# A change to a kernel

A Trainium2 kernel in raw Bass. Each change is traced through the code before it is run; then its result is given, and at the end why.

## The inputs

From the reference program:

~~~python
D_MODEL = 1024
BATCH = 1
SEQ = 512
DEPTH = 2
N_MIXERS = 2
N_SSD_LAYERS = (DEPTH + 1) // 2
N_HGRN_LAYERS = DEPTH // 2
SSD_EXPAND = 2
SSD_D_INNER = SSD_EXPAND * D_MODEL
SSD_HEAD_DIM = 64
SSD_N_HEADS = SSD_D_INNER // SSD_HEAD_DIM
SSD_N_GROUPS = 4
SSD_HEADS_PER_GROUP = SSD_N_HEADS // SSD_N_GROUPS
SSD_D_STATE = 128
SSD_CONV_WIDTH = 4
SSD_CHUNK = 128
SSD_BC_DIM = SSD_N_GROUPS * SSD_D_STATE
SSD_CONV_DIM = SSD_D_INNER + 2 * SSD_BC_DIM
SSD_IN_DIM = SSD_D_INNER + SSD_CONV_DIM + SSD_N_HEADS
HGRN_EXPAND = 128
HGRN_N_HEADS = D_MODEL // HGRN_EXPAND
HGRN_HEAD_V = D_MODEL // HGRN_N_HEADS
HGRN_CHUNK = 64
HGRN_IN_DIM = 4 * D_MODEL
D_FF = 4 * D_MODEL
PLE_DIM = 256
DEEPNORM_ALPHA = (2.0 * DEPTH) ** 0.25
DEEPNORM_BETA = (8.0 * DEPTH) ** -0.25
LN_EPS = 1e-5
RMS_EPS = 1e-5
DEPTH_2 = 1
N_MEM = 256
MIX_WIDTH = D_MODEL
MEM_HEADS = 4
MEM_WIDTH = MIX_WIDTH // 4
MEM_HEAD_DIM = MEM_WIDTH // MEM_HEADS
MAIN_WIDTH = MIX_WIDTH - MEM_WIDTH
MLA_HEADS = 12
def setup_inputs(seed=0):
    out = dict(first_inputs(seed))
    for name, value in second_inputs(seed + 1).items():
        if name != "x":
            out[name + "_2"] = value
    return out
def setup_inputs(seed=0):
    import zlib
    import numpy as np
    out = dict(_drawn_inputs(seed))
    spreads = {}
    factors = {'ssd_conv_b': 6.378,
     'ssd_d': 8.0,
     'ssd_norm_w': 8.0,
     'hgrn_norm_w': 8.0,
     'norm_g_l0_2': 8.0,
     'q_norm_g_l0_2': 8.0,
     'kv_norm_g_l0_2': 8.0,
     'mem_norm_g_l0_2': 8.0,
     'final_norm_g_2': 2.785}
    for name, (base, spread) in spreads.items():
        noise = np.random.default_rng([zlib.crc32(name.encode()), seed]).standard_normal(out[name].shape)
        drawn = base * np.exp(spread * noise) if base else spread * noise
        out[name] = __import__('jax').numpy.asarray(drawn.astype(out[name].dtype))
    for name, factor in factors.items():
        out[name] = (out[name] * factor).astype(out[name].dtype)
    return out
~~~

## The kernel

This version passes the check below. Parts that the changes do not touch are left out, as marked.

~~~python
from contextlib import ExitStack
import numpy as np
import concourse.bass as bass
from concourse import mybir
ALU = mybir.AluOpType
ACT = mybir.ActivationFunctionType
AX = mybir.AxisListType
F32 = mybir.dt.float32
I32 = mybir.dt.int32
F32R = mybir.dt.float32r
ds = bass.ds
P = 128
T = 512
NT = T // P
# ... lines 15 to 18 left out
DEPTH = 2
# ... lines 20 to 27 left out
KP = PLE // P
S_IN = 2 * D
S_HEADS, S_P, S_GROUPS, S_N = 32, 64, 4, 128
S_HPG = S_HEADS // S_GROUPS
# ... lines 32 to 34 left out
DT_ROW = P - S_HEADS
# ... lines 36 to 54 left out
C_ID, C_TRI, C_ONE, C_MASK = 0, P, 2 * P, 3 * P
C_FREQ = C_MASK + (LEVELS + 1) * P
C_ALL = C_FREQ + HR
# ... lines 58 to 68 left out
def shape_constants():
    c = np.zeros((P, C_ALL), np.float32)
    r = np.arange(P)
    c[:, C_ID:C_ID + P] = np.eye(P)
# ... lines 73 to 83 left out
        self.before = [0] * 8
        self.table = {}
    def stage(self, stage, uses, turns=1):
        per = [0] * 8
        for name, b in uses:
            self.table[stage, name] = (b, self.before[b] + per[b], b)
            per[b] += 1
        for name, b in uses:
            bank, first, _ = self.table[stage, name]
            self.table[stage, name] = (bank, first, per[bank])
        for b in range(8):
            self.before[b] += per[b] * turns
    def at(self, stage, name, i=0):
# ... lines 97 to 100 left out
def build(nc, x, p, cst, par_a, par_b, w_ssd, w_dt, dt_bias, a_log, d_skip, w_ssd_out, w_hgrn, w_hgrn_out,
          ln_g, ln_b, w_mlp1, w_mlp2, w_gate, w_proj, mem, pos, w_mla, w_uq, w_ukv, w_mem, w_mla_out, fin_g, out):
    with ExitStack() as ctx:
# ... lines 104 to 116 left out
        con = sb("con", [P, C_ALL])
# ... lines 118 to 121 left out
        pT_base = nc.sbuf_base - 4 * DEPTH * KP * T
# ... lines 123 to 128 left out
        psum = ctx.enter_context(nc.psum_tensor("psum", [P, 8, HALF], F32))
        tri = con[:, C_TRI:C_TRI + P]
        ones = con[:, C_ONE:C_ONE + P]
        at = [0]
        def carve(*shape):
            n = int(np.prod(shape))
            assert at[0] + n <= ARENA, (at[0], n)
            v = arena[:, at[0]:at[0] + n]
            at[0] += n
            if len(shape) == 2:
                v = v.rearrange("p (a b) -> p a b", a=shape[0])
            if len(shape) == 3:
                v = v.rearrange("p (a b c) -> p a b c", a=shape[0], b=shape[1])
            return v
# ... lines 143 to 154 left out
        assert at[0] == 26112
        CT = carve(T)
        Btok = carve(NT, P)
        CBm = carve(NT, P)
        ybuf = carve(HALF)
        yoff = carve(HALF)
        small = carve(5, S_HEADS)
        dbias, aneg, dskip, dtmp, _ = [small[:, n, :] for n in range(5)]
        dt_all = carve(NT, S_HEADS)
        da = carve(NT, S_HEADS)
        acs = carve(NT, S_HEADS)
        tot = carve(NT, S_HEADS)
        decay_end = carve(NT, S_HEADS)
        ecs = carve(NT, S_HEADS)
        edec = carve(NT, S_HEADS)
        ssq = carve(S_GROUPS, NT)
        srs = carve(2, S_GROUPS, NT)
        sp1, sp2 = [zs[:, 1, n * P:(n + 1) * P].rearrange("p (t h) -> p t h", t=NT) for n in range(2)]
        wdt = xw[:].rearrange("p t d -> p (t d)")[:, 0:KD * P].rearrange("p (k n) -> p k n", k=KD)
# ... lines 174 to 183 left out
        def over(name, base, *shape):
            return nc.alloc_sbuf_tensor_at(name, [P, *shape], F32R, offset=base)
        in_hi, in_lo = over("in_hi", fT_base, KD, T), over("in_lo", res_base, KD, T)
        bc_lo = over("bc_lo", gb_base, KD, 256)
        x_lo, z_lo = over("x_lo", slots_base, KD, HALF), over("z_lo", slots_base + 4 * 4096, KD, HALF)
        rings = [part(f"ring{n}", ring_first + n * KD * 256, KD, 256) for n in range(3)]
# ... lines 190 to 195 stand in the diff
                return z_his[g % 2], z_lo
            first = {"bc": 2 * (g % 2), "x01": 1, "x23": 2 - 2 * (g % 2)}[unit]
            return rings[first], (bc_lo if unit == "bc" else x_lo[:, :, 0:256] if unit == "x01" else x_lo[:, :, 256:512])
        def ssd_split(g, unit, n):
            return g * GROUP_SPLITS + SPLITS[unit] + n + 1
# ... lines 201 to 207 left out
        first_hi, first_lo = over("first_hi", fT_base, KD, HALF), z_lo
# ... lines 209 to 240 left out
        qT_hi, qT_lo = part("qT_hi", 17920, 2, T), over("qT_lo", gb_base + 4 * D, 2, T)
# ... lines 242 to 263 left out
        m_hi = over("m_hi", fT_base, KD, T)
        cqT_hi, cqT_lo = over("cqT_hi", pT_base, KQ, T), over("cqT_lo", gb_base, KQ, T)
        ckvT_hi, ckvT_lo = over("ckvT_hi", fT_base, KKV, T), over("ckvT_lo", fT_base + 4 * KKV * T, KKV, T)
# ... lines 267 to 280 left out
        bank_full = [sem(f"bank_full{b}") for b in range(8)]
        bank_free = [sem(f"bank_free{b}") for b in range(8)]
# ... lines 283 to 293 left out
        out_done = sem("out_done")
        named = {}
        def sig(name):
            if name not in named:
                named[name] = sem(name)
# ... lines 299 to 305 stand in the diff
                        + [(("yt", c), (6, 7, 0, 1)[c]) for c in range(NT) if g] + [(("x", 1), 3), (("acs", 2), 6), (("acs", 3), 7),
                           (("x", 2), 0), ("CB", 4), ("BT", 5), (("xt", 0), 6), (("x", 3), 1), (("acs", 4), 7),
                           (("xt", 1), 5), (("acs", 5), 4), (("z", 0), 2), (("xt", 2), 6), (("acs", 6), 7), (("z", 1), 3),
                           (("xt", 3), 4), (("acs", 7), 5), (("z", 2), 0), (("z", 3), 1), (("st", 0), 6), (("st", 1), 7),
                           (("st", 2), 4), (("yd", 0), 5), (("yd", 1), 6), (("yo", 1), 7), (("yd", 2), 2), (("yo", 2), 4),
                           (("yd", 3), 3), (("yo", 3), 0 if last else 1)])
        def norm_banks(stage, first=4):
# ... lines 313 to 371 left out
        def slot_of(stage, n=0):
# ... lines 373 to 379 left out
        def landed(pe, stage, n=0, i=0, per=0):
            u = unit0[stage] + n
            pe.wait_ge(units_landed[u % 2], LAND * (u // 2 + 1) + i * (LAND * (per // 2)))
        def wait_taken(eng, stage, name, i=0):
            b, n = banks.at(stage, name, i)
            eng.wait_ge(bank_free[b], n + 1)
        def wait_full(eng, stage, name, i=0):
# ... lines 387 to 389 left out
        def wait_filled_before(eng, stage, name, i=0):
# ... lines 391 to 397 left out
        def _(sp):
            def slot_free(stage, n=0, i=0, per=0):
                u = unit0[stage] + n
                if stage in in_parts + ("uq", "ukv") and u - 2 in split_units:
                    sp.wait_ge(low_made, (split_units.index(u - 2) + 1) * KD + i * (per * KD))
                    sp.sem_inc(sig("slot_given"), 1)
                elif stage == "hgrn" and not per:
                    sp.wait_ge(low_made, (split_units.index(u - 2) + 1) * KD)
                    sp.sem_inc(sig("slot_given"), 1)
                elif stage == "hgrn" or stage == "proj1" or stage == "hgrn_out" and n == 0:
                    head = {"hgrn": n, "proj1": H_HEADS, "hgrn_out": H_HEADS + 1}[stage]
                    sp.wait_ge(sig("cols_low"), 3 * (head - 1) + i * (3 * per))
                    sp.sem_inc(sig("slot_given"), 1)
                elif stage == "mla_out":
                    sp.wait_ge(sig(("uq_low", "ukv_low")[n]), (KQ, KKV)[n])
                    sp.sem_inc(sig("slot_given"), 1)
                elif u >= 2:
                    sp.wait_ge(units_begun, u + i * per)
                    sp.sem_inc(sig("slot_given"), 1)
# ... lines 417 to 430 left out
            sp.dma_start(con[:, 0:C_MASK], cst[:, 0:C_MASK]).then_inc(con_in, 16)
# ... lines 432 to 443 left out
            for dst, src in ((dbias, dt_bias), (aneg, a_log), (dskip, d_skip)):
# ... lines 445 to 449 left out
            sp.dma_start(con[:, C_MASK:], cst[:, C_MASK:]).then_inc(sig("masks_in"), 16)
# ... lines 451 to 537 left out
        def _(pe):
            def claim(stage, name, i=0):
                b, n = banks.at(stage, name, i)
                if not isinstance(n, int) or n > 0:
                    pe.wait_ge(bank_free[b], n)
                return b
            def turn(b, cols, src, kp=P, mp=P):
                return pe.transpose(psum[0:mp, b, cols:cols + kp], src, con[0:kp, C_ID:C_ID + kp])
            def turn_rows(stage, src, t, wait_sem, n, hs=range(2)):
                pe.wait_ge(wait_sem, n)
                for h in hs:
                    b = claim(stage, (t, h))
                    for c in range(4):
                        m = turn(b, c * P, src[:, t, (4 * h + c) * P:(4 * h + c + 1) * P])
# ... lines 552 to 571 left out
            for t in range(NT):
                pe.wait_ge(x_in[t], 16)
                for h in range(2):
                    b = claim("start", ("x", t, h))
                    for c in range(4):
                        m = turn(b, c * P, x_rows[:, t, (4 * h + c) * P:(4 * h + c + 1) * P])
# ... lines 578 to 587 left out
            turn(b, 0, s_par[0:A_ROWS, 0, :], A_ROWS).then_inc(bank_full[b], 1)
            b = claim("start", "par_b")
            turn(b, 0, s_par[0:B_ROWS, 1, :], B_ROWS).then_inc(bank_full[b], 1)
            def turn_dt():
                pe.wait_ge(sig("dt_rows"), 1)
                b = claim("dt", "dtt")
                for t in range(NT):
                    m = pe.transpose(psum[:, b, t * S_HEADS:(t + 1) * S_HEADS], dtT[DT_ROW:P, t * P:(t + 1) * P],
                                     con[DT_ROW:P, C_ID + DT_ROW:C_ID + P])
                m.then_inc(bank_full[b], 1)
            def decay_sums():
                pe.wait_ge(sig("da_ready"), 1)
                for name, left in (("acs", tri), ("tot", ones)):
                    b = claim("dt", name)
# ... lines 602 to 607 stand in the diff
                    b = claim(stage, ("yt", c))
                    for k in range(4):
                        m = turn(b, k * P, xr[:, c, k * P:(k + 1) * P])
                    m.then_inc(bank_full[b], 1)
            def ssd_group(g):
# ... lines 613 to 620 left out
                        m = passes(psum[:, b, :], (hi_lo[0][:, k, cols], hi_lo[1][:, k, cols]), (in_hi[:, k, :], in_lo[:, k, :]),
                                   k == 0, k == KD - 1)
                        if name == ("x", 0) and k == 0:
                            m.then_inc(units_begun, 1)
                    m.then_inc(bank_full[b], 1)
# ... lines 626 to 634 stand in the diff
                    for t in range(NT):
                        m = turn(b, t * P, cv[:, (mm_ + 2) % 3, t * P:(t + 1) * P])
                    m.then_inc(bank_full[b], 1)
                def z_tile(t):
                    b = claim(stage, ("z", t))
# ... lines 640 to 647 left out
                    m.then_inc(bank_full[b], 1)
                feature_block("B", "bc", bc_part, 0, True)
                if g == 0:
                    turn_dt()
                feature_block("C", "bc", bc_part, P, False)
                if g == 0:
# ... lines 654 to 660 stand in the diff
                    y_turn(stage, g - 1)
                feature_block(("x", 1), "x01", x01, P, False)
                spread_sums(2)
                spread_sums(3)
                feature_block(("x", 2), "x23", x23, 0, True)
                pe.wait_ge(sig("conv_silu"), g * 6 + 2)
# ... lines 667 to 672 left out
                for t in range(NT):
                    m = turn(b, t * P, BT[:, t * P:(t + 1) * P])
# ... lines 675 to 688 left out
                if g == S_GROUPS - 1:
                    wait_taken(pe, stage, ("z", NT - 1))
                    pe.sem_inc(sig("inputs_used"), 1)
# ... lines 692 to 714 left out
            def turn_p():
                pe.wait_ge(p_in, 16 * DEPTH)
                for i in range(DEPTH):
                    for k in range(KP):
                        b = claim("p_turn", ("p", i, k))
                        for t in range(NT):
                            m = turn(b, t * P, s_p[i][:, t, k * P:(k + 1) * P])
# ... lines 722 to 1006 left out
            def mem_turn(m_):
                pe.wait_ge(sig("mem_normed"), m_ + 1)
                for h in range(2):
                    b = claim("memT", (m_, h))
                    for c in range(4):
                        m = turn(b, c * P, mem_tok[:, m_, (4 * h + c) * P:(4 * h + c + 1) * P])
# ... lines 1013 to 1056 left out
            def lora_turn(stage, name, src, nk, t):
                wait_taken(pe, name, t)
                b = claim(stage, t)
                for c in range(nk):
                    m = turn(b, c * P, src[:, t, c * P:(c + 1) * P])
# ... lines 1062 to 1094 left out
            def turn_head(stage, name, i, par, nth):
                pe.wait_ge(sig("head_rows"), nth + 1)
                for src, n in ((hq, "qt"), (hk, "kt")):
                    b = claim(stage, name(n), i)
                    for t in range(NT):
                        m = turn(b, t * P, src[:, par, t, :], P, QK)
                    m.then_inc(bank_full[b], 1)
            def weigh(stage, name, i, nk, values, next_scores=None, turn_next=None, before=None, beside=None):
                for t in range(NT + 1):
                    if t < NT:
# ... lines 1105 to 1109 left out
                        for c in range(nk):
                            m = turn(b, c * P, prob[:, t % 2, c * P:(c + 1) * P])
# ... lines 1112 to 1159 left out
            def branch_turn(k):
                pe.wait_ge(sig("branch_gated"), heads_in(k))
                b = claim("branchT", k)
                for t in range(NT):
                    m = turn(b, t * P, branch[:, t, k * P:(k + 1) * P])
# ... lines 1165 to 1212 left out
        def _(act):
            def full(stage, name, i=0):
                return wait_full(act, stage, name, i)
            def turned_out(stage, t, gain=None, bias=None, name=lambda t, h: (t, h), half=0):
                b = full(stage, name(t, half))
                if gain is None:
                    act.copy(fT[:, 0:4, t * P:(t + 1) * P], by_block(psum[:, b, :])).then_inc(bank_free[b], 1)
                    return
                for c in range(4):
                    k = 4 * half + c
# ... lines 1223 to 1228 left out
            for t in range(NT):
                for h in range(2):
                    b = full("start", ("x", t, h))
                    act.copy(in_hi[:, 4 * h:4 * h + 4, t * P:(t + 1) * P], by_block(psum[:, b, :])).then_inc(sig("x_high"), 1)
            act.wait_ge(sig("wdt_in"), 16)
            for n in range(4):
                act.copy(wdt_hi[:, 2 * n:2 * n + 2, :], wdt[:, 2 * n:2 * n + 2, :]).then_inc(sig("wdt_high"), 1)
            def ssd_high(g, unit):
                hi = ssd_parts(g, unit)[0]
                if unit == "z":
                    act.wait_ge(units_landed[1], LAND * (g + 1))
                    for k in range(KD):
                        act.copy(hi[:, k, :], as_k(slots[1])[:, k, :]).then_inc(sig("ssd_high"), 1)
# ... lines 1242 to 1248 left out
                for n in range(4):
                    act.copy(hi[:, 2 * n:2 * n + 2, :], raw[:, 2 * n:2 * n + 2, :]).then_inc(sig("ssd_high"), 1)
            ssd_high(0, "bc")
            wait_taken(act, "dt", "dtt")
            act.activation(sp2, sp1, ACT.Abs)
            act.drain()
            act.activation(sp2, sp2, ACT.Exp, scale=-1.0)
            act.drain()
# ... lines 1257 to 1262 stand in the diff
            act.activation(decay_end, decay_end, ACT.Exp)
            act.activation(ecs, acs, ACT.Exp)
            act.activation(edec, tot, ACT.Exp).then_inc(sig("decays"), 1)
            wait_taken(act, "start", "par")
            wait_taken(act, "start", "par_b")
            def y_out(stage, g, c):
                b = full(stage, ("yt", c))
                dst = (yT_a, yT_b)[g // 2][:, 4 * (g % 2):4 * (g % 2) + 4, c * P:(c + 1) * P]
                act.copy(dst, by_block(psum[:, b, :])).then_inc(bank_free[b], 1)
# ... lines 1272 to 1278 left out
            def ssd_group(g):
# ... lines 1280 to 1289 left out
                def exp_diff(j):
                    b = full(stage, ("acs", j))
                    h = g * S_HPG + j
                    for t in range(NT):
                        m = act.activation(Mh[:, j, t * P:(t + 1) * P], psum[:, b, t * P:(t + 1) * P], ACT.Relu, scale=-1.0,
                                           bias=acs[:, t, h:h + 1])
# ... lines 1296 to 1298 left out
                def x_out(m):
                    b = full(stage, ("xt", m))
                    act.copy(xr[:, :, m * P:(m + 1) * P], by_block(psum[:, b, :])).then_inc(bank_free[b], 1)
# ... lines 1302 to 1319 left out
                act.copy(Btok, by_block(psum[:, b, :])).then_inc(bank_free[b], 1)
# ... lines 1321 to 1339 left out
                else:
                    for k in range(KD):
                        out_high(0, k)
                        act.copy(yT_hi[0][:, k, :], yT_a[:, k, :]).then_inc(sig("yT_high"), 1)
# ... lines 1344 to 1351 left out
            for k in range(4):
                act.copy(yT_hi[1][:, k, :], yT_b[:, k, :]).then_inc(sig("yT_high"), 1)
            def y_out_high(c):
                b = full("ssd_out", ("yt", c))
                act.copy(yT_hi[1][:, 4:8, c * P:(c + 1) * P], by_block(psum[:, b, :])).then_inc(sig("yT_high"), 1)
# ... lines 1357 to 1365 left out
            def split_high(stage, n=0, i=0, per=0, follows=True, ks=range(KD)):
                landed(act, stage, n, i, per)
                u = part0[stage] + n
                for k in ks:
                    if follows:
                        act.wait_ge(blocks_begun, (u - 1) * KD + (k + 2) + i * (per * KD))
                    act.copy(w_hi[:, k, :], as_k(slot_of(stage, n))[:, k, :]).then_inc(high_made, 1)
            def input_parts(stage, t):
# ... lines 1374 to 1376 left out
                act.copy(f_hi[:, :, tokens], fT[:, :, tokens]).then_inc(input_high, 1)
# ... lines 1378 to 1380 left out
            def tile_out(stage, t, gain, bias):
                for h in range(2):
                    turned_out(stage, t, gain, bias, half=h)
                input_parts(stage, t)
            def projected(stage, i, j):
                t, h = j // NHALF, j % NHALF
                b = full(stage, (h, t))
                act.copy(pp(i, t)[:, h * HALF:(h + 1) * HALF], psum[:, b, :]).then_inc(bank_free[b], 1)
            def norm_to_mlp(i):
# ... lines 1390 to 1392 left out
                for t in range(1, NT):
                    turned_out(stage, t - 1, gain, bias)
                    root(n, t)
                    turned_out(stage, t - 1, gain, bias, half=1)
# ... lines 1397 to 1431 left out
            def mlp(i):
                stage = f"mlp{i}"
                def quarter(q, last=False):
                    for n in range(2):
# ... lines 1436 to 1441 left out
                        def high(c):
                            act.wait_ge(sig("squared"), done + (c + 1) + q * KD)
                            act.copy(hid_hi[:, 4 * n + c, :], sq[:, c % 3, :]).then_inc(sig("hidden_high"), 1)
# ... lines 1445 to 1472 left out
            for i in range(DEPTH):
                for k in range(KP):
                    b = full("p_turn", ("p", i, k))
                    act.copy(pT[:, i, k, :], psum[:, b, :]).then_inc(bank_free[b], 1)
# ... lines 1477 to 1479 left out
            def first_cols_high(c):
                cols = slice(c * P, (c + 1 + (c == 2)) * P)
                act.copy(first_hi[:, :, cols], as_k(slot_of("hgrn"))[:, :, cols]).then_inc(sig("cols_high"), 1)
            def turn_high(t, h):
                b = full("turn0", (t, h))
                act.copy(f_hi[:, 4 * h:4 * h + 4, t * P:(t + 1) * P], by_block(psum[:, b, :])).then_inc(sig("turn_high"), 1)
# ... lines 1486 to 1501 left out
            def split_cols_high(par, c):
                cols = slice(c * P, (c + 1 + (c == 2)) * P)
                act.copy(w_hi[:, :, cols], as_k(slot_of("hgrn", par))[:, :, cols]).then_inc(sig("cols_high"), 1)
            def gates(par, h):
                b = full("hgrn", "q", h)
                act.copy(f_q[:, par, :], psum[:, b, :]).then_inc(bank_free[b], 1)
# ... lines 1508 to 1516 left out
            def values(par, h):
                for n in range(2):
                    b = full("hgrn", f"vg{n}", h)
                    v = psum[:, b, :].rearrange("p (t s l) -> p t s l", t=2, s=2)
                    act.copy(f_v[:, par, 2 * n:2 * n + 2, :], v[:, :, 0, :])
# ... lines 1522 to 1548 left out
            def out_parts(ks):
                for k in ks:
                    split_high("hgrn_out", follows=False, ks=(k,))
                    wait_taken(act, "hgrn", "ot", k)
                    act.copy(o_hi[:, k, :], oT[:, k, :]).then_inc(sig("o_high"), 1)
# ... lines 1554 to 1629 left out
            def mla_high(t):
                for h in range(2):
                    b = full("norm_mla", (t, h))
                    act.copy(m_hi[:, 4 * h:4 * h + 4, t * P:(t + 1) * P], by_block(psum[:, b, :])).then_inc(sig("mla_high"), 1)
# ... lines 1634 to 1645 left out
            for c in range(2):
                b = full("memkv", ("k", c))
                act.copy(kmT[:, c, :], psum[:, b, 0:NMEM]).then_inc(bank_free[b], 1)
            mla_high(2)
            for m_ in range(MT):
                b = full("memkv", ("v", m_))
                act.copy(v_mem[:, m_, :], psum[:, b, 0:MEM_W]).then_inc(bank_free[b], 1)
# ... lines 1653 to 1659 left out
            def lora_high(stage, dst, nk, t):
                b = full(stage, t)
                act.copy(dst[:, :, t * P:(t + 1) * P], by_block(psum[:, b, 0:nk * P], nk)).then_inc(sig(f"{stage}_high"), 1)
# ... lines 1663 to 1674 left out
            for c in range(2):
                b = full("qm", c)
                act.copy(qmT[:, c, :], psum[:, b, :]).then_inc(bank_free[b], 1)
# ... lines 1678 to 1695 left out
            def q_rows(n, t):
                b = full("uq", (n, t))
                act.copy(q_tok[:, t, n * Q_LORA:(n + 1) * Q_LORA], psum[:, b, 0:Q_LORA]).then_inc(bank_free[b], 1)
# ... lines 1699 to 1707 left out
            def kv_rows(n, t):
# ... lines 1709 to 1711 left out
                act.copy(k4[:, :, 0:NOPE], kv[:, :, 0, :])
                act.copy(v_tok[:, t, n * 256:(n + 1) * 256].rearrange("p (h d) -> p h d", h=4), kv[:, :, 1, :])\
# ... lines 1714 to 1718 left out
            def softmax(stage, name, i, nth, par, this, nxt, turns, beside=None):
                def prob_turned(t):
# ... lines 1721 to 1725 left out
                    act.copy(probT[:, t % 2, 0:this[0]], psum[:, b, 0:this[0]]).then_inc(bank_free[b], 1)
# ... lines 1727 to 1730 left out
                if turns:
                    b = full(stage, name("kt"), i)
                    act.copy(kT_hi[0:QK, par, :], psum[0:QK, b, :]).then_inc(sig("head_high"), 1)
                exp(nth, par, 2, *this)
                if turns:
                    b = full(stage, name("qt"), i)
                    act.copy(qT_hi[0:QK, par, :], psum[0:QK, b, :]).then_inc(sig("head_high"), 1)
# ... lines 1738 to 1749 left out
            def out_high(h, k):
                act.copy(out_his[h][:, k, :], as_k(slot_of("mla_out", h))[:, k, :]).then_inc(sig("out_high"), 1)
            def branch_high(k):
                b = full("branchT", k)
                act.copy(m_hi[:, k, :], psum[:, b, :]).then_inc(sig("branch_high"), 1)
# ... lines 1755 to 1787 left out
        def _(dve):
            def full(stage, name, i=0):
                return wait_full(dve, stage, name, i)
            def turned_out(stage, t, gain=None, bias=None, name=lambda t, h: (t, h)):
# ... lines 1792 to 1795 left out
                for c in range(4, 8):
                    src, dst = psum[:, b, (c - 4) * P:(c - 3) * P], fT[:, c, t * P:(t + 1) * P]
                    m = dve.tensor_scalar(dst, src, col_b[:, gain + c:gain + c + 1],
                                          0.0 if bias is None else col_b[:, bias + c:bias + c + 1], ALU.mult, ALU.add)
                m.then_inc(bank_free[b], 1)
            dve.memset(eps_h[:], RMS_EPS).then_inc(sig("eps_set"), 1)
            for t in range(NT):
                for h in range(2):
# ... lines 1804 to 1806 left out
                    dve.tensor_tensor(in_lo[piece], by_block(psum[:, b, :]), in_hi[piece].bitcast(F32),
                                      ALU.subtract).then_inc(bank_free[b], 1)
            for n in range(4):
                dve.wait_ge(sig("wdt_high"), n + 1)
                ks = slice(2 * n, 2 * n + 2)
                dve.tensor_tensor(wdt_lo[:, ks, :], wdt[:, ks, :], wdt_hi[:, ks, :].bitcast(F32),
                                  ALU.subtract).then_inc(sig("wdt_low"), 1)
            def ssd_low(g, unit):
# ... lines 1815 to 1818 left out
                for n in range(KD // step):
                    ks = slice(step * n, step * n + step)
                    dve.wait_ge(sig("ssd_high"), ssd_split(g, unit, n))
                    dve.tensor_tensor(lo[:, ks, :], raw[:, ks, :], hi[:, ks, :].bitcast(F32),
                                      ALU.subtract).then_inc(sig("ssd_low"), 1)
# ... lines 1824 to 1826 left out
            dve.sem_inc(bank_free[b], 1)
# ... lines 1828 to 1831 left out
            def heads_on_all(v):
                return v.unsqueeze(1).broadcast_to([P, NT, S_HEADS])
            def chunk_heads(b):
                return psum[:, b, 0:NT * S_HEADS].rearrange("p (t h) -> p t h", t=NT)
            dve.wait_ge(ssd_small_in, 48)
            b = full("dt", "dtt")
            dve.tensor_tensor(sp1, chunk_heads(b), heads_on_all(dbias), ALU.add).then_inc(bank_free[b], 1)
            dve.wait_ge(sig("softplus_ln"), 1)
            dve.scalar_tensor_tensor(dt_all, sp1, 0.0, sp2, ALU.max, ALU.add)
            dve.tensor_scalar(aneg, aneg, -1.0, None, ALU.mult)
            dve.drain()
            dve.tensor_tensor(da, dt_all, heads_on_all(aneg), ALU.mult).then_inc(sig("da_ready"), 1)
            b = full("dt", "acs")
            dve.tensor_copy(acs, chunk_heads(b)).then_inc(bank_free[b], 1)
            b = full("dt", "tot")
# ... lines 1847 to 1852 stand in the diff
                return ap.rearrange("p (h d) -> p h d", h=nh)
            def y_out(stage, g, c):
                b = full(stage, ("yt", c))
                dst = (yT_a, yT_b)[g // 2][:, 4 * (g % 2):4 * (g % 2) + 4, c * P:(c + 1) * P]
                dve.tensor_copy(dst, by_block(psum[:, b, :])).then_inc(bank_free[b], 1)
            def out_low(n, k):
                row = B_SN + (n % 2) * KD + k
                dve.wait_ge(high_made, n * KD + k + 1)
                dve.scalar_tensor_tensor(w_lo[:, k, :], as_k(slot_of("ssd_out", n))[:, k, :], col_b[:, row:row + 1],
                                         w_hi[:, k, :].bitcast(F32), ALU.mult, ALU.subtract).then_inc(low_made, 1)
            def yT_parts(half, k):
                dve.wait_ge(sig("yT_high"), half * KD + k + 1)
                dve.tensor_tensor(yT_lo[half][:, k, :], (yT_a, yT_b)[half][:, k, :], yT_hi[half][:, k, :].bitcast(F32),
                                  ALU.subtract).then_inc(sig("yT_low"), 1)
            def ssd_group(g):
                stage = f"ssd{g}"
                def taps(n, name, blk):
                    dve.wait_ge(sig("conv_begun"), g * 6 + (n + 1))
                    b = banks.at(stage, name)[0]
                    for back in range(1, TAPS):
                        at_ = blk + A_CW + (3 - back) * CONV_BLOCKS
                        m = dve.scalar_tensor_tensor(cv[:, n % 3, back:T], psum[:, b, 0:T - back], col_a[:, at_:at_ + 1],
                                                     cv[:, n % 3, back:T], ALU.mult, ALU.add)
# ... lines 1876 to 1882 left out
                def x_dt(m):
# ... lines 1884 to 1887 left out
                    dve.tensor_tensor(dst, src, dt_all[:, :, h:h + 2].unsqueeze(3)
                                      .broadcast_to([P, NT, 2, S_P]), ALU.mult).then_inc(sig("xdt_ready"), 1)
# ... lines 1890 to 1900 left out
                dve.tensor_tensor(CBm, by_block(psum[:, b, :]), tri.unsqueeze(1).broadcast_to([P, NT, P]), ALU.mult)\
# ... lines 1902 to 1917 left out
                for c in range(NT - 1):
                    if c:
                        dve.tensor_tensor(by_head(prev[:, c, :], S_HPG), by_head(prev[:, c - 1, :], S_HPG),
                                          edec[:, c, heads].unsqueeze(2).broadcast_to([P, S_HPG, S_P]), ALU.mult)
                        dve.drain()
                    b = full(stage, ("st", c))
                    if c:
                        dve.tensor_tensor(prev[:, c, :], prev[:, c, :], psum[:, b, :], ALU.add).then_inc(bank_free[b], 1)
# ... lines 1926 to 1933 left out
                for c in range(NT):
# ... lines 1935 to 1937 left out
                    dve.tensor_tensor(ybuf, psum[:, b, :], xr[:, c, :], ALU.add).then_inc(bank_free[b], 1)
                    if c:
                        b = full(stage, ("yo", c))
                        dve.tensor_tensor(by_head(yoff, S_HPG), by_head(psum[:, b, :], S_HPG),
                                          ecs[:, c, heads].unsqueeze(2).broadcast_to([P, S_HPG, S_P]), ALU.mult)\
                            .then_inc(bank_free[b], 1)
                        dve.drain()
                        dve.tensor_tensor(ybuf, ybuf, yoff, ALU.add)
# ... lines 1946 to 1949 left out
                dve.tensor_scalar(srs[:, 0, g, :], ssq[:, g, :], 1.0 / HALF, RMS_EPS, ALU.mult, ALU.add).then_inc(sig("sms_ready"), 1)
# ... lines 1951 to 1965 left out
            for c in range(NT):
                b = banks.at("ssd_out", ("yt", c))[0]
                dve.wait_ge(sig("yT_high"), KD + 4 + c + 1)
                m = dve.tensor_tensor(yT_lo[1][:, 4:8, c * P:(c + 1) * P], by_block(psum[:, b, :]),
                                      yT_hi[1][:, 4:8, c * P:(c + 1) * P].bitcast(F32), ALU.subtract).then_inc(bank_free[b], 1)
            dve.drain()
            dve.sem_inc(sig("yT_low"), 4)
# ... lines 1973 to 1978 left out
            def stats(src, t, eps, centred, hs=range(2)):
# ... lines 1980 to 1984 left out
                if not centred:
                    dve.scalar_tensor_tensor(mv[:, t, 1:2], mv[:, t, 0:1], mv[:, t, 0:1], mv[:, t, 1:2], ALU.mult, ALU.add)
                    dve.drain()
                return dve.tensor_scalar(ms[:, t, 0:1], mv[:, t, 1:2], eps, None, ALU.add)
            def norm(t, src, dst, eps, centred, gain=None):
# ... lines 1990 to 1994 left out
                if centred:
                    return dve.tensor_scalar(dst, src, mv[:, t, 0:1], ms[:, t, 2:3], ALU.subtract, ALU.mult)
# ... lines 1997 to 2000 left out
            def split_low(stage, n=0, i=0, per=0, ks=range(KD)):
                first = (part0[stage] + n) * KD
                for k in ks:
                    dve.wait_ge(high_made, first + (k + 1) + i * (per * KD))
                    dve.tensor_tensor(w_lo[:, k, :], as_k(slot_of(stage, n))[:, k, :], w_hi[:, k, :].bitcast(F32),
                                      ALU.subtract).then_inc(low_made, 1)
            def input_parts(t):
                dve.wait_ge(input_high, NT * inputs_split[0] + t + 1)
                tokens = slice(t * P, (t + 1) * P)
                dve.tensor_tensor(f_lo[:, :, tokens], fT[:, :, tokens], f_hi[:, :, tokens].bitcast(F32),
                                  ALU.subtract).then_inc(input_low, 1)
            def norm_rows(t):
                norm(t, rn[:, t, :], rn[:, t, :], LN_EPS, True).then_inc(norm_ready, 1)
            def mixer_and_norm(out_stage, mlp_stage, between=None):
                def add(t, h):
                    b = full(out_stage, (h, t))
                    cols = slice(h * HALF, (h + 1) * HALF)
                    dve.scalar_tensor_tensor(rn[:, t, cols], res[:, t, cols], ALPHA, psum[:, b, :], ALU.mult, ALU.add)\
                        .then_inc(bank_free[b], 1)
                for t in range(NT):
                    if out_stage == "ssd_out":
                        dve.wait_ge(x_in[t], 32)
                    add(t, 0)
# ... lines 2024 to 2026 left out
                for t in range(NT):
# ... lines 2028 to 2030 left out
                    add(t, 1)
# ... lines 2032 to 2038 left out
            def mlp(i):
                stage = f"mlp{i}"
                def hidden(n, q):
                    def low(c):
                        dve.wait_ge(sig("hidden_high"), (KF * i + 4 * n + c + 1) + q * KD)
                        dve.tensor_tensor(hid_lo[:, 4 * n + c, :], sq[:, c % 3, :], hid_hi[:, 4 * n + c, :].bitcast(F32),
                                          ALU.subtract).then_inc(sig("hidden_low"), 1)
# ... lines 2046 to 2053 left out
                def add(t, h, q):
                    b = full(stage, (MLP_UNITS[2 + h], t), q)
                    cols = slice(h * HALF, (h + 1) * HALF)
                    dve.tensor_tensor(rn[:, t, cols], rn[:, t, cols], psum[:, b, :], ALU.add).then_inc(bank_free[b], 1)
# ... lines 2058 to 2061 left out
                with dve.Fori(0, QUARTERS - 1) as q:
# ... lines 2063 to 2065 left out
                    for h in range(NHALF):
                        dve.drain()
                        for t in range(NT):
                            add(t, h, q)
# ... lines 2070 to 2075 left out
                for t in range(NT):
                    add(t, 0, q)
                dve.drain()
                for t in range(NT):
                    half_stats(rn[:, t, :], t, 0)
                    if t == 2:
                        add(t, 1, q)
# ... lines 2083 to 2087 left out
                    else:
                        add(t, 1, q)
# ... lines 2090 to 2109 left out
            def half_gate(i, h, t):
# ... lines 2111 to 2115 left out
                dve.tensor_tensor(res[:, t, cols], res[:, t, cols], sg[:, t, cols], ALU.add)\
# ... lines 2117 to 2124 left out
            def first_cols_low(c):
                dve.wait_ge(sig("cols_high"), c + 1)
                cols = slice(c * P, (c + 1 + (c == 2)) * P)
                dve.tensor_tensor(first_lo[:, :, cols], as_k(slot_of("hgrn"))[:, :, cols], first_hi[:, :, cols].bitcast(F32),
                                  ALU.subtract).then_inc(sig("cols_low"), 1)
            turned = [0]
            def turn_low(t, h):
# ... lines 2132 to 2135 left out
                dve.tensor_tensor(f_lo[piece], by_block(psum[:, b, :]), f_hi[piece].bitcast(F32),
                                  ALU.subtract).then_inc(bank_free[b], 1)
# ... lines 2138 to 2152 left out
            def split_cols_low(par, h, c):
                dve.wait_ge(sig("cols_high"), h * 3 + (c + 1))
                cols = slice(c * P, (c + 1 + (c == 2)) * P)
                dve.tensor_tensor(w_lo[:, :, cols], as_k(slot_of("hgrn", par))[:, :, cols], w_hi[:, :, cols].bitcast(F32),
                                  ALU.subtract).then_inc(sig("cols_low"), 1)
            def head_gates(par, h):
# ... lines 2159 to 2162 left out
                dve.tensor_tensor(f_t[:, 0, :], f_t[:, 1, :], psum[:, b, :], ALU.subtract).then_inc(bank_free[b], 1)
# ... lines 2164 to 2167 left out
            def from_middle(par, h, n):
                half = 64 >> n
# ... lines 2170 to 2183 left out
            def take(par, h, n):
                b = full("hgrn", ("lev", n), h)
                dve.sem_inc(sig("level_filled"), 1)
# ... lines 2187 to 2206 left out
            def out_parts(ks):
                for k in ks:
                    split_low("hgrn_out", ks=(k,))
                    dve.wait_ge(sig("o_high"), k + 1)
                    dve.tensor_tensor(o_lo[:, k, :], oT[:, k, :], o_hi[:, k, :].bitcast(F32), ALU.subtract).then_inc(sig("o_low"), 1)
            def head_core(par, h, first=False, splits=True, last=False):
# ... lines 2213 to 2240 left out
                for c in range(NT - 1):
                    b = full("hgrn", ("st", c), h)
                    if c:
                        dve.scalar_tensor_tensor(state[:, c, :], state[:, c - 1, :], elast[:, c:c + 1], psum[:, b, 0:P],
                                                 ALU.mult, ALU.add).then_inc(bank_free[b], 1)
# ... lines 2246 to 2284 left out
            def mla_low(t):
                for h in range(2):
# ... lines 2287 to 2289 left out
                    dve.tensor_tensor(f_lo[piece], by_block(psum[:, b, :]), m_hi[piece].bitcast(F32),
                                      ALU.subtract).then_inc(bank_free[b], 1)
            def gained_low(stage, n, width, ks=range(KD)):
                for k in ks:
                    dve.wait_ge(high_made, (part0[stage] + n) * KD + k + 1)
                    dve.scalar_tensor_tensor(w_lo[:, k, 0:width], as_k(slot_of(stage, n), width)[:, k, :], col_b[:, B_NG + k:B_NG + k + 1],
                                             w_hi[:, k, 0:width].bitcast(F32), ALU.mult, ALU.subtract).then_inc(low_made, 1)
# ... lines 2297 to 2344 left out
            def lora_rows(name, s, width, dst, t):
# ... lines 2346 to 2353 left out
                dve.tensor_scalar(r[:, 8:9], r[:, 7:8], EPS, None, ALU.add).then_inc(sig(f"{name}_ms"), 1)
# ... lines 2355 to 2362 left out
            def lora_low(stage, hi, lo, nk, t):
# ... lines 2364 to 2366 left out
                dve.tensor_tensor(lo[:, :, tokens], by_block(psum[:, b, 0:nk * P], nk), hi[:, :, tokens].bitcast(F32),
                                  ALU.subtract).then_inc(bank_free[b], 1)
            def unit_low(name, hi, lo, nk, width, gain):
                for k in range(nk):
                    dve.wait_ge(sig(f"{name}_high"), k + 1)
                    dve.scalar_tensor_tensor(lo[:, k, :], slot_of(name)[:, k * width:(k + 1) * width], col_b[:, gain + k:gain + k + 1],
                                             hi[:, k, :].bitcast(F32), ALU.mult, ALU.subtract).then_inc(sig(f"{name}_low"), 1)
# ... lines 2374 to 2454 left out
            def out_low(h, k):
                dve.wait_ge(sig("out_high"), KD * h + out_slices.index(k) + 1)
                dve.tensor_tensor(out_los[h][:, k, :], as_k(slot_of("mla_out", h))[:, k, :], out_his[h][:, k, :].bitcast(F32),
                                  ALU.subtract).then_inc(sig("out_low"), 1)
            def branch_low(k):
                dve.wait_ge(sig("branch_high"), out_slices.index(k) + 1)
                b = banks.at("branchT", k)[0]
                dve.tensor_tensor(branch_lo[:, k, :], psum[:, b, :], m_hi[:, k, :].bitcast(F32), ALU.subtract).then_inc(bank_free[b], 1)
# ... lines 2463 to 2492 left out
            for h in range(NHALF):
                dve.drain()
                for t in range(NT):
# ... lines 2496 to 2499 left out
                    dve.tensor_tensor(rn[:, t, cols], res[:, t, cols], psum[:, b, :], ALU.add).then_inc(bank_free[b], 1)
# ... lines 2501 to 2504 left out
        def _(pool):
            pool.wait_ge(ssd_small_in, 48)
            pool.wait_ge(sig("decays"), 1)
            with pool.Fori(0, S_GROUPS) as g:
                for m in range(4):
# ... lines 2510 to 2512 left out
                    pool.tensor_tensor(heads(xw), heads(xdt), decay_end[:, :, ds(g * S_HPG + 2 * m, 2)].unsqueeze(3)
                                       .broadcast_to([P, NT, 2, S_P]), ALU.mult).then_inc(sig("xw_ready"), 1)
                    pool.tensor_tensor(heads(xr), heads(xr), dskip[:, ds(g * S_HPG + 2 * m, 2)].unsqueeze(1).unsqueeze(3)
                                       .broadcast_to([P, NT, 2, S_P]), ALU.mult).then_inc(sig("xD_ready"), 1)
# ... lines 2517 to 2520 left out
            def residual(n):
                pool.wait_ge(gb_in, 32 * (n + 1))
                for t in range(NT):
# ... lines 2524 to 2526 left out
                    pool.tensor_tensor(res[:, t, :], res[:, t, :], gb[:, 1, :], ALU.add).then_inc(res_ready, 1)
# ... lines 2528 to 2612 left out
~~~

## The check

Each version is built for the chip and then run in the instruction-level simulator with its race detector on. The run must end, and the outputs must be finite and agree with the reference within bounds. A version can fail by a data race, a semaphore race, a deadlock, NaN or inf, wrong values, a read of memory that it has not written, or a refusal by the build. The simulator fills memory that was never written with NaN and refuses most reads of bytes that still belong to an earlier tile. The race detector takes semaphore waits and drains, with what follows from them, as order. Queue order serves between TensorE's matmuls and transposes, except in the row-tile case below; on another engine it does not order a compute instruction's write after an earlier compute instruction's read, whatever the distance. It also counts as data races, when nothing orders them, two engines on one PSUM bank and 32-partition quadrant, reads included; two matmuls from different row tiles of one tiling mode into one bank and quadrant; and two Pool instructions in which different Q7 cores both read or both write the same 16 partitions, the cores being counted from each operand's start partition. A wait on an engine's compute instruction covers its earlier compute instructions. Most reads of SBUF or PSUM bytes last written under another tensor's name are refused, padding included.

## Change 1, to the kernel above

~~~diff
--- before.py
+++ after.py
@@ -190,6 +190,7 @@
         z_his = [part(f"z_hi{n}", ring_first + n * KD * 256, KD, HALF) for n in range(2)]
         yT_hi = [over("yT_hi_a", fT_base, KD, T), part("yT_hi_b", 0, KD, T)]
         yT_lo = [part("yT_lo_a", 13824, KD, T), part("yT_lo_b", 9728, KD, T)]
+        sums_parts, picks = over("sums_parts", pT_base, T), over("picks", pT_base + 4 * T, S_HEADS)
         wdt_hi, wdt_lo = part("wdt_hi", xdt_first, KD, P), part("wdt_lo", xw_first, KD, P)
         def ssd_parts(g, unit):
             if unit == "z":
@@ -299,7 +300,7 @@
             return named[name]
         banks = Banks()
         banks.stage("start", [("par", 0), ("par_b", 1)] + [(("x", t, h), 2 + (2 * t + h) % 4) for t in range(NT) for h in range(2)])
-        banks.stage("dt", [("dt", 4), ("dtt", 5), ("acs", 6), ("tot", 7)])
+        banks.stage("dt", [("dt", 4), ("dtt", 5), ("acs", 6), ("tot", 7), ("acsT", 4)])
         for g in range(S_GROUPS):
             last = g == S_GROUPS - 1
             banks.stage(f"ssd{g}", [("B", 0), ("C", 1), (("x", 0), 2), (("acs", 0), 4), (("acs", 1), 5)]
@@ -602,6 +603,11 @@
                     for t in range(NT):
                         m = pe.matmul(psum[:, b, t * S_HEADS:(t + 1) * S_HEADS], left, da[:, t, :], start=True, stop=True)
                     m.then_inc(bank_full[b], 1)
+                b = claim("dt", "acsT")
+                for t in range(NT):
+                    m = pe.matmul(psum[0:2 * S_HEADS, b, t * P:(t + 1) * P],
+                                  da[:, t, :].unsqueeze(1).broadcast_to([P, 2, S_HEADS]), tri, start=True, stop=True)
+                m.then_inc(bank_full[b], 1)
             def y_turn(stage, g):
                 for c in range(NT):
                     pe.wait_ge(sig("y_normed"), g * NT + c + 1)
@@ -626,9 +632,8 @@
                 def spread_sums(j):
                     b = claim(stage, ("acs", j))
                     h = g * S_HPG + j
-                    for t in range(NT):
-                        m = turn(b, t * P, acs[:, t, h:h + 1].broadcast_to([P, P]))
-                    m.then_inc(bank_full[b], 1)
+                    pe.matmul(psum[:, b, :], picks[0:2 * S_HEADS, h:h + 1].broadcast_to([2 * S_HEADS, P]),
+                              sums_parts[0:2 * S_HEADS, :], start=True, stop=True).then_inc(bank_full[b], 1)
                 def x_turn(mm_):
                     pe.wait_ge(sig("conv_silu"), g * 6 + (3 + mm_))
                     b = claim(stage, ("xt", mm_))
@@ -654,7 +659,7 @@
                     decay_sums()
                 feature_block(("x", 0), "x01", x01, 0, True)
                 if g == 0:
-                    pe.wait_ge(sig("sums_ready"), 1)
+                    pe.wait_ge(sig("sums_low"), 1)
                 spread_sums(0)
                 spread_sums(1)
                 if g:
@@ -1257,6 +1262,8 @@
             act.activation(sp2, sp2, ACT.Ln, bias=1.0)
             act.wait_ge(ssd_small_in, 48)
             act.activation(aneg, aneg, ACT.Exp).then_inc(sig("softplus_ln"), 1)
+            b = full("dt", "acsT")
+            act.copy(sums_parts[0:2 * S_HEADS, :], psum[0:2 * S_HEADS, b, :]).then_inc(sig("sums_high"), 1)
             ssd_high(0, "x01")
             ssd_high(0, "x23")
             act.wait_ge(sig("sums_ready"), 1)
@@ -1847,6 +1854,14 @@
             dve.tensor_copy(tot, chunk_heads(b)).then_inc(bank_free[b], 1)
             dve.drain()
             dve.tensor_tensor(decay_end, tot, acs, ALU.subtract).then_inc(sig("sums_ready"), 1)
+            b = full("dt", "acsT")
+            half = slice(S_HEADS, 2 * S_HEADS)
+            dve.tensor_tensor(picks[0:2 * S_HEADS, :], con[0:2 * S_HEADS, C_ID:C_ID + S_HEADS],
+                              con[0:2 * S_HEADS, C_ID + S_HEADS:C_ID + 2 * S_HEADS], ALU.add)
+            dve.wait_ge(sig("sums_high"), 1)
+            dve.tensor_tensor(sums_parts[half, :], psum[half, b, :], sums_parts[half, :].bitcast(F32), ALU.subtract)\
+                .then_inc(sig("sums_low"), 1)
+            dve.sem_inc(bank_free[b], 1)
             ssd_low(0, "x01")
             ssd_low(0, "x23")
             def by_head(ap, nh):
~~~

### Trace

1. The hunks in order.
   - `sums_parts` [128, 512] F32R is placed at `pT_base` and `picks` [128, 32] F32R at `pT_base + 2048`.
   - Stage `dt` gets `("acsT", 4)`, a second turn on bank 4.
   - PE `decay_sums` adds four M=64 matmuls into bank 4.
   - `spread_sums` becomes one K=64 matmul in place of four transposes.
   - PE's wait moves from `sums_ready` to `sums_low`.
   - ACT copies acsT into `sums_parts` and raises `sums_high`.
   - DVE builds `picks`, writes the low half, raises `sums_low`, then does `sem_inc(bank_free[b])`.

2. Space. `pT_base = nc.sbuf_base - 4 * DEPTH * KP * T` gives 4·2·2·512 = 8192 bytes, and `pT[:, i, k, :]` has that shape. The new names use bytes 0 to 2047 and 2048 to 2175, so they fit without overlapping. Nothing is allocated anew. The printed users of this area are `pT` (turned out after the SSD work) and `cqT_hi` (in the MLA part). ACT writes `pT` after `full("p_turn", ...)`, an increment PE gives after its last SSD group. A wait on that covers PE's earlier reads of `sums_parts`. Other early users in lines left out cannot be seen.

3. acsT arithmetic. `tri` as left with `da` as moving gives acs[n, h] = Σk tri[k, n]·da[k, h]. The new matmul has `da` repeated as stationary and `tri` moving, so out[m, n] = Σk da[k, t, m mod 32]·tri[k, n]. That equals acs[n, t, h] in rows h and 32+h. Columns t·128 to t·128+127 for t = 0..3 fill the 512 floats of one bank. Each matmul clears bits with `start=True` but needs no accumulation, and clearing leaves earlier data in place.

4. Operand form. The stationary is [128, 2, 32] with a step of 0 on the middle dim, and partitions come from dim 0. The total is 64 columns for 64 output partitions, start partition 0. The Trainium skill's pattern of one start and step/count pairs can encode this. Whether the builder wants a two-dimensional stationary is not shown.

5. `picks`: rows 0..31 of `con[:, C_ID:C_ID+32]` are the identity and rows 32..63 are zero. The second slice is the reverse. The sum has ones at rows h and 32+h of column h. Both inputs and the output start at partition 0. Does DVE have an order after the load of `con`? It has passed `full("dt", "acsT")`, raised by PE matmuls that read `tri` from the same load that PE must have awaited for its transposes. The order follows through PE.

6. Spread value. For h = 9 the stationary is 128 copies of column 9, so out[m, n] = hi[9, n] + lo[9, n]. The old transpose of a broadcast column gave acs[n, t, 9] in every row m: the same layout. K=64 on both operands, both starting at partition 0, N=512, both F32R.

7. Precision. ACT's F32R copy gives the high part, and `psum[half] - sums_parts[half]` gives its remainder, rounded again to F32R. Rows 32..63 of the PSUM output repeat rows 0..31, so the subtraction uses matching values. The pair keeps nearly the whole fp32 sum, as in the kernel's other splits, and multiplication by 1 adds nothing. `exp_diff` takes Relu of acs[m] − acs[n], so a tiny negative diagonal becomes 0. No value fault appears.

8. SBUF ordering of `sums_parts`. ACT writes rows 0..63 after the full wait, DVE waits `sums_high` before it reads and rewrites rows 32..63, and PE waits `sums_low`. That wait covers DVE's earlier `picks` write and, through `sums_high`, ACT's write. The DVE instruction has in1 and output at the same addresses, exactly aligned, with PSUM as the other input, so it has one PSUM input and all starts are at partition 32. Rows 64..127 of both tensors are never read.

9. Bank 4. ACT's read and DVE's read are ordered by `sums_high`; the `picks` instruction touches no PSUM. `dve.sem_inc(bank_free[b], 1)` follows the subtraction with no drain. The Trainium skill states that such a sequencer increment is no completion signal. Could PE overwrite bank 4 early? The next entry on bank 4 is `("acs", 0)`, after B 0, C 1 and x0 2. PE meets `pe.wait_ge(sig("sums_low"), 1)` before `spread_sums(0)`, and `sums_low` is attached to the subtraction. The early increment therefore exposes nothing.

10. Counts. Within `dt`, "dt" takes turn n and acsT n+1 on bank 4; `per[b]` and `before[b]` shift later turns by one. There is one `bank_full` increment on the fourth matmul and one `bank_free`. Only DVE frees this turn, and ACT's later free of `acs 0` needs PE's claim, which needs this increment. No wait can be met by a different increment. A printed `dve.sem_inc(bank_free[b], 1)` on DVE frees the first "dt" turn, though the line that sets its `b` is left out. Its rows must exist before `turn_dt` passes `dt_rows`, and `da_ready` follows from them.

11. Deadlock. ACT now waits for acsT before `ssd_high(0, "x01")`. PE reaches `decay_sums` after blocks B and C, which need `bc`, and ACT issued `ssd_high(0, "bc")` earlier. `da_ready` needs `softplus_ln`, which ACT raises before the new wait. Banks 0 and 1 had to be claimed before "acs" and "tot" were filled, which DVE already awaited. PE does not need x01 until after `decay_sums`. DVE's `sums_high` wait is met by ACT directly after acsT. DVE then does `ssd_low(0, "x01")`, while ACT proceeds to `ssd_high`. No cycle closes.

12. Removed wait and row tiles. `sums_low` comes later on DVE than `sums_ready`, so nothing is lost, and PE no longer reads `acs` in `spread_sums`. ACT still waits `sums_ready` before using `decay_end` and `acs`. Bank 5 had K=32 transposes at row 96 for `dtt`; `acs 1` comes there with K=64 after DVE's evacuation. Within a bank, new and old tilings are separated by full and free waits. Later groups j = 0..7 claim their banks as before.

13. Weighing. No printed line gives a fault. The riskiest access is PE's rewrite of bank 4 after the undrained increment, closed by the `sums_low` wait. What remains is an unseen early user of `pT_base` and the builder's view of the three-dimensional stationary. The forecast is a pass.

Verdict before the run: it passes the check (chance of passing: 84 in 100).

### Result

The version was refused by the build.

~~~text
AssertionError: matmul: the stationary operand (lhsT) lowers to [[29920, 128], [0, 2], [1, 32]], which must be a [K, M] pattern with exactly one free dimension (got 3 dims including the partition dim); slice or rearrange lhsT so its free dims merge (the compiler back end: "RHS AP can only have one free dimension")
  line 538, in build: @block.tensor
  line 729, in _: ssd_group(g)
  line 659, in ssd_group: decay_sums()
  line 608, in decay_sums: m = pe.matmul(psum[0:2 * S_HEADS, b, t * P:(t + 1) * P],
~~~

## Trying a fix

Step 4 of the trace left this open. The message's [[29920, 128], [0, 2], [1, 32]] is `da[:, t, :].unsqueeze(1).broadcast_to([P, 2, S_HEADS])`: 128 partitions, a step of 0 taken twice, then 32 heads. Steps 0 and 1 cannot merge into the single free dimension required. A repair needs a plain stationary.

~~~diff
--- before.py
+++ after.py
@@ -606,6 +606,5 @@
                 b = claim("dt", "acsT")
                 for t in range(NT):
-                    m = pe.matmul(psum[0:2 * S_HEADS, b, t * P:(t + 1) * P],
-                                  da[:, t, :].unsqueeze(1).broadcast_to([P, 2, S_HEADS]), tri, start=True, stop=True)
+                    m = pe.matmul(psum[0:S_HEADS, b, t * P:(t + 1) * P], da[:, t, :], tri, start=True, stop=True)
                 m.then_inc(bank_full[b], 1)
             def y_turn(stage, g):
@@ -1264,5 +1263,5 @@
             act.activation(aneg, aneg, ACT.Exp).then_inc(sig("softplus_ln"), 1)
             b = full("dt", "acsT")
-            act.copy(sums_parts[0:2 * S_HEADS, :], psum[0:2 * S_HEADS, b, :]).then_inc(sig("sums_high"), 1)
+            act.copy(sums_parts[0:S_HEADS, :], psum[0:S_HEADS, b, :]).then_inc(sig("sums_high"), 1)
             ssd_high(0, "x01")
             ssd_high(0, "x23")
@@ -1860,5 +1859,5 @@
                               con[0:2 * S_HEADS, C_ID + S_HEADS:C_ID + 2 * S_HEADS], ALU.add)
             dve.wait_ge(sig("sums_high"), 1)
-            dve.tensor_tensor(sums_parts[half, :], psum[half, b, :], sums_parts[half, :].bitcast(F32), ALU.subtract)\
+            dve.tensor_tensor(sums_parts[half, :], psum[0:S_HEADS, b, :], sums_parts[0:S_HEADS, :].bitcast(F32), ALU.subtract)\
                 .then_inc(sig("sums_low"), 1)
             dve.sem_inc(bank_free[b], 1)
~~~

The stationary is now `da[:, t, :]`, with one free dimension of 32. ACT writes high rows 0 to 31, and DVE subtracts them and writes the remainder to rows 32 to 63, so `picks` still adds both parts. All waits and counts stay. The new risk is the DVE output starting at partition 32 while both inputs start at 0. The broadcast stationary in `spread_sums` has one free dimension. Unseen users of `pT_base` remain a smaller risk. Chance of passing: 82 in 100.

The patched version passed the check.

The pass confirms that `da[:, t, :]` is an accepted stationary and that, in the simulator, DVE may write rows 32 to 63 from inputs that start at row 0; nothing was run on a chip. The patch cures the fault for the check. It keeps the single K=64 spread matmul and every wait, and gives up only the repeated sums in PSUM rows 32 to 63. The three edits were tested together, none alone.

## Why change 1 failed

The rule comes from the build's message: a matmul's stationary may have one free dimension. Two free dimensions merge only if the outer step equals the inner count times the inner step, here 32·1 = 32, and a repeat has an outer step of 0. Before the change `da[:, t, :]` was only the moving operand of the acs and tot matmuls, with `tri` and `ones` as plain stationaries.

On a chip. The build refuses this version, so no program exists and nothing reaches a chip.

The trace in hindsight. Step 4 wrote the operand down correctly but took the general start and step/count encoding as enough for a matmul's weights, and left open whether the builder takes it. Step 13 then weighed that open question as small, so its "No printed line gives a fault" is false.

The code gave a hint: `left` in the acs and tot matmuls and the new `picks` operand each have one free dimension, while the repeated `da` has two that cannot merge. The repeat was also not needed in the matmul: the patched version computes the sums once and lets DVE place the low half 32 rows further on.

Steps 9 and 11, on bank 4 and on deadlock, hold for the patched version too, since its waits and counts are the same.

To carry over. When a change repeats a matmul's stationary operand with `unsqueeze` and `broadcast_to`, write out its step/count pairs and check that the free dims merge into one; a step of 0 over a block of several elements does not, while a single column broadcast does.
